# A change to a kernel

A Trainium2 kernel in raw Bass. Each change is traced through the code before it is run; then its result is given, and at the end why.

## The inputs

From the reference program:

~~~python
D_MODEL = 1024
BATCH = 1
SEQ = 256
DEPTH = 2
GRID_W = 64
CTX_LEN = 256
N_MIXERS = 3
CHUNK = 64
EPS = 1e-6
ALPHA = (2 * DEPTH) ** 0.25
BETA = (8 * DEPTH) ** -0.25
M_INNER = 2 * D_MODEL
M_HEADS = 4
M_DV = M_INNER // M_HEADS
M_DQK = M_DV // 2
M_CONV = 3
A_HEADS = 8
A_QLORA = 384
A_KVLORA = 256
A_DNOPE = 128
A_DROPE = 64
A_DV = 128
ROPE_BASE = 10000.0
Q_BLOCK = 128
G_HEADS = 4
G_DK = D_MODEL // (2 * G_HEADS)
G_DV = D_MODEL // G_HEADS
G_RANK = 16
G_TAU = 16.0
FFN_DIM = 2816
FFN_CONV = 3
D_MIX = D_MODEL
N_MIXERS_2 = 4
GROUP_W = D_MIX // N_MIXERS_2
N_PARTS = 10
D_IN = N_PARTS * GROUP_W
CONV_A_K = 31
DIFF_HEADS = 4
DIFF_DQK = GROUP_W // (2 * DIFF_HEADS)
DIFF_DV = 2 * DIFF_DQK
ROPE_HALF = DIFF_DQK // 2
CHUNK_2 = 128
SG_GROUPS = 4
SG_DIM = GROUP_W // SG_GROUPS
CONV_D_K = 3
D_FF = 4 * D_MODEL
_drawn_inputs = setup_inputs
def setup_inputs(seed=0):
    out = dict(first_inputs(seed))
    for name, value in second_inputs(seed + 1).items():
        if name != "x":
            out[name + "_2"] = value
    return out
def setup_inputs(seed=0):
    import zlib
    import numpy as np
    out = dict(_drawn_inputs(seed))
    spreads = {}
    factors = {'ada_b': 3.916,
     'ffn_conv_b': 8.0,
     'm_conv_b': 6.625,
     'm_norm_g': 8.0,
     'a_w_dq': 8.0,
     'a_q_norm': 8.0,
     'a_w_uq': 8.0,
     'a_w_dkv': 4.399,
     'a_kv_norm': 8.0,
     'a_w_ukv': 3.143,
     'a_w_out': 4.073,
     'conv_a_b_2': 8.0,
     'ln_a_g_2': 7.239,
     'ln_a_b_2': 64.0,
     'lam_q1_2': 3.938,
     'lam_k1_2': 5.672,
     'lam_q2_2': 8.0,
     'lam_k2_2': 8.0,
     'subln_g_2': 7.194,
     'sg_ln_g_2': 7.737,
     'sg_ln_b_2': 64.0,
     'sg_b_2': 7.562,
     'norm2_g_2': 3.477}
    for name, (base, spread) in spreads.items():
        noise = np.random.default_rng([zlib.crc32(name.encode()), seed]).standard_normal(out[name].shape)
        drawn = base * np.exp(spread * noise) if base else spread * noise
        out[name] = jnp.asarray(drawn.astype(out[name].dtype))
    for name, factor in factors.items():
        out[name] = (out[name] * factor).astype(out[name].dtype)
    return out
~~~

## The kernel

This version passes the check below. Parts that the changes do not touch are left out, as marked.

~~~python
import math
from contextlib import ExitStack
import numpy as np
import concourse.bass as bass
from concourse import mybir
F32 = mybir.dt.float32
F32R = mybir.dt.float32r
ALU = mybir.AluOpType
ACT = mybir.ActivationFunctionType
AX_X = mybir.AxisListType.X
P = 128
D = 1024
DT = D // P
CTX = 256
T = 512
LAT = slice(CTX, T)
# ... lines 17 to 19 left out
FFN_T = 22
MLA_H = 8
RING = 4
BANKS = 4
UNIT = 1024
# ... lines 25 to 28 left out
ADA_RING = 2
MLA_SCALE = 192 ** -0.5
DIFF_SCALE = 32 ** -0.5
ADA_PACE = {"og": (1, 1), "up": (0, 1), "v": (1, 1), "qk": (1, 1), "mo": (1, 1), "f1": (0, 1), "z0": (0, 1), "z1": (0, 1),
            "g0out0": (1, 1), "f0out0": (1, 1), "dq": (0, 1), "uqn": (0, 1),
            "uqr": (0, 1), "aout": (0, 1), "ukv": (1, 1), "g0out1": (1, 1)}
FRONT = {"f0in0": 2, "dkv": 1, "dkr": 1, "wo0": 2, "wo1": 2}
OUTER = 6
def halves(full):
    return [(slice(0, CTX), 1), (LAT, 0)] if full else [(LAT, 0)]
def rng(full):
    return slice(0, T) if full else LAT
# ... lines 41 to 49 left out
        self.order = order or range(row0, row0 + k_tiles)
        self.chunks = [list(range(k, min(k + self.kc, k_tiles))) for k in range(0, k_tiles, self.kc)]
        self.nch = len(self.chunks)
        self.tpg = 4 if token_major else self.width // P
        self.n_tiles = self.tpg * len(groups)
Z_TILES = ((2, 0), (2, 1), (0, 0), (1, 0), (0, 1), (1, 1), (6, 0), (6, 1), (7, 0), (7, 1), (8, 0), (8, 1), (9, 0), (9, 1),
           (5, 0), (5, 1))
# ... lines 57 to 62 stand in the diff
    return [(h, blocks) for h in range(4) for blocks in ([(0, 1)] if full else []) + [(2,), (3,)]]
def conv_taps():
    first = [(k, 0) for k in range(12)]
    both = [(k, j) for i in range(19) for k, j in ((i, 1), (12 + i, 0))]
    return first + both + [(k, 1) for k in range(19, 31)]
def plan():
    g256 = lambda n, at=0: [span(at + i * 256, width=256) for i in range(n)]
# ... lines 70 to 84 left out
    out += [Linear("dkv", "a_w_dkv", 8, [span(0, width=256)]),
# ... lines 86 to 93 left out
            Linear("aout", "a_w_out", 8, g256(4), full=False, freed_by="dve")]
# ... lines 95 to 166 left out
def two_stacks(nc, A):
    with ExitStack() as ctx:
# ... lines 169 to 171 left out
        def sem(name):
            if name not in sems:
                sems[name] = ctx.enter_context(nc.semaphore(name))
            return sems[name]
# ... lines 176 to 183 left out
        ident = sb("ident", [P, P])
# ... lines 185 to 187 left out
        small = sb("small", [P, 64])
# ... lines 189 to 193 left out
        X = xv[:, 0:8 * T].rearrange("p (t n) -> p t n", n=T)
        TMP = xv[:, 8 * T:16 * T].rearrange("p (t n) -> p t n", n=T)
# ... lines 196 to 235 left out
        with ExitStack() as st:
            vec2 = sb("vec2", [P, NV2], F32, st)
            h_hi = sb("h_hi", [P, 8, T], F32R, st)
            h_lo = sb("h_lo", [P, 8, T], F32R, st)
# ... lines 240 to 242 left out
            with ExitStack() as inner:
                ckv = sb("ckv", [P, 2, T], F32, inner)
# ... lines 245 to 249 left out
                qn = sb("qn", [P, 8, CTX], F32, inner)
                qr = sb("qr", [P, 4, CTX], F32, inner)
                kn = sb("kn", [P, 8, T], F32, inner)
                kr = sb("kr", [P, T], F32, inner)
                vm = sb("vm", [P, 4, D], F32, inner)
# ... lines 255 to 264 left out
                probs = sb("probs", [P, 2, 2, T], F32, inner)
                probs_t = sb("probs_t", [P, 4, T], F32, inner)
                drope = sb("drope", [P, 2, CTX], F32, inner)
                drot = sb("drot", [P, 2, P], F32, inner)
        PS = ctx.enter_context(nc.psum_tensor("PS", [P, 8, T], F32))
        block = ctx.enter_context(nc.Block())
        def w_slot(u):
# ... lines 272 to 279 stand in the diff
                               ("bg", small[0:4, 0:4]), ("lam", small[0:32, 56:64])):
                sp.dma_start(tile, A[name]).then_inc(sem("consts_in"), 16)
            sp.dma_start(cond_row, A["crow"][0:1, :]).then_inc(sem("crow_in0"), 16)
            for i in (4, 0, 5, 1, 6, 2, 7, 3):
                dst = (xv[:] if i < 4 else qk[:].rearrange("p t n -> p (t n)"))[:, (i % 4) * 2 * UNIT:(i % 4 + 1) * 2 * UNIT]
                sp.dma_start(dst, A["ada0"][i]).then_inc(sem(f"ada0_in{i}"), 16)
            ada_out = 0
            for u in range(len(UNITS)):
# ... lines 288 to 294 left out
                while ada_out < len(ADA_MACS) and (ada_out < ADA_RING or ADA_MACS[ada_out - ADA_RING][0] + RING - 1 <= u):
                    if ada_out >= ADA_RING:
                        sp.wait_ge(sem("ada_mac"), ada_steps(ada_out - ADA_RING + 1))
                    slot = ada_out % ADA_RING
                    sp.dma_start(ada_ring[:, slot, :], A["ada"][ada_out]).then_inc(sem(f"ada_in{slot}"), 16)
# ... lines 300 to 302 left out
        def _(pool):
            pool.wait_ge(sem("h_lo"), 8)
# ... lines 305 to 335 left out
            pool.wait_ge(sem("h_lo"), 8 * 3)
            pool.dma_start(X[:, :, 0:CTX], A["ctx2"]).then_inc(sem("ctx2_in"), 16)
            for l in range(2):
                pool.wait_ge(sem("tile_done"), LIN[f"kv{l}"].t0)
                for name, dst, src in (("drope", drope, A["drope"]), ("drot", drot, A["drot"]), ("sgw", sgw, A["sgw"][l])):
                    pool.dma_start(dst[:], src).then_inc(sem("mix_in"), 16)
# ... lines 342 to 345 left out
            pool.dma_start(A["out"], X[:, :, LAT]).then_inc(sem("out_done"), 16)
        @block.tensor
        def _(pe):
# ... lines 349 to 365 left out
            def linear(name, hi, lo, ready=(), each=None, behind=None, between=None):
# ... lines 367 to 370 left out
                for g in range(FRONT.get(name, 0), len(ph.groups)):
                    for c, ks in enumerate(ph.chunks):
# ... lines 373 to 375 left out
                        for m in range(ph.tpg):
# ... lines 377 to 380 left out
                            for kk, k in enumerate(ks):
                                if each and g == 0 and m == 0:
                                    pe.wait_ge(sem(each[0]), each[1] + k + 1)
# ... lines 384 to 404 left out
            def front(names, hi, lo, each):
# ... lines 406 to 423 left out
                for k in range(OUTER):
                    pe.wait_ge(sem(each[0]), each[1] + k + 1)
                    for ph, g, m in parts:
                        products(ph, g, m, k)
                for ph, g, m in parts:
                    for k in range(OUTER, 8):
                        if (ph, g, m) == parts[0]:
                            pe.wait_ge(sem(each[0]), each[1] + k + 1)
# ... lines 432 to 445 left out
            def residual_product(name, hi, lo, full, mean, **more):
                r = rng(full)
                if mean:
                    n, width = nln[0], T if full else CTX
                    def first_sum(g):
                        if g == 1:
                            pe.wait_ge(sem("tiles_added"), nacc[0] + 1)
                            pe.matmul(PS[:, 4, r], ones[:], MEAN[:, r], start=True, stop=True).then_inc(sem("shift_sum"), 1)
                    linear(name, hi, lo, behind=first_sum, **more)
                    nln[0] += 1
                    nacc[0] += 7
                    nsq[0] += 8
                    pe.wait_ge(sem("tiles_added"), nacc[0])
                    pe.matmul(PS[:, 4, r], ones[:], MEAN[:, r], start=True, stop=False)
                    pe.wait_ge(sem("var"), ncall[0])
                    ncall[0] += 1
                    pe.wait_ge(sem("sq_used"), nsq[0] - 1)
                    pe.matmul(PS[:, 5, r], ones[:], RSTD[:, r], start=True, stop=False)
                    pe.wait_ge(sem("free_dve"), LIN[name].free0 + 8)
                    pe.matmul(PS[:, 4, r], ones[:], X[:, 7, r], start=False, stop=True).then_inc(sem("xsum"), 1)
                    pe.wait_ge(sem("sq_made"), nsq[0])
                    pe.matmul(PS[:, 5, r], ones[:], SQ(nsq[0] - 1)[:, 0:width], start=False, stop=True).then_inc(sem("sq_used"), 1)
                else:
                    linear(name, hi, lo, **more)
                    pe.wait_ge(sem("var"), ncall[0])
                    ncall[0] += 1
                    nsq[0] += 8
                    pe.wait_ge(sem("sq_used"), nsq[0])
                    pe.matmul(PS[:, 5, r], ones[:], RSTD[:, r], start=True, stop=True).then_inc(sem("xsum"), 1)
                if name != "g1out1":
                    keep_busy(({True: 14, False: 8} if mean else {True: 14, False: 7})[full])
# ... lines 477 to 534 left out
            def head_scores(h):
# ... lines 536 to 538 left out
                for b in range(4):
                    if h:
                        pe.wait_ge(sem("pv_used"), 4 * h - 4 + (1, 1, 2, 3)[b])
                    bank, cols = score_span(b)
# ... lines 543 to 546 left out
            def turn_weights(h):
                for b in range(4):
# ... lines 549 to 553 left out
                    for s in range(2 if b < 2 else 4):
                        bank, at = ((4, 5, 3, 3)[s], b * P if s < 2 else (s - 2) * CTX + (b - 2) * P)
# ... lines 556 to 566 left out
            def turn_heads(h, banks):
# ... lines 568 to 570 left out
                for e in range(4):
                    if e == 3 and h < NH - 1:
                        pe.wait_ge(sem("wraw"), 8 * (h + 2))
                    for b in range(4):
                        mm = pe.transpose(PS[:, banks[e], b * P:(b + 1) * P], gated(h, b)[:, e * P:(e + 1) * P], ident[:])
# ... lines 576 to 592 left out
            residual_product("mout", *heads, True, True, ready=[("pv_used", 14)], each=("hs_lo", 0), between=behind_mout)
            def feed_forward(tag, full, n_h):
                mean, n = tag[0] == "f", 11 if tag[0] == "f" else 16
                if f"{tag}in0" in FRONT:
                    front((f"{tag}in0",), *hx(full), ("h_lo", 8 * n_h))
                    linear(f"{tag}in0", *hx(full))
                else:
                    linear(f"{tag}in0", *hx(full), each=("h_lo", 8 * n_h))
                linear(f"{tag}out0", *hid(full), each=("hid_lo", hid0[tag]))
                linear(f"{tag}in1", *hx(full))
                residual_product(f"{tag}out1", *hid(full), full, mean, each=("hid_lo", hid0[tag] + n))
            feed_forward("f0", True, 1)
            hl = (lambda k: h_hi[:, k, LAT], lambda k: h_lo[:, k, LAT])
            front(("dkv", "dkr"), *hx(True), ("h_lo", 16))
            sum_squares(2, 5, slice(0, T), ones[:], T)
            linear("dq", *hl)
            ckv_x = (lambda k: ckv_hi[:, k, :], lambda k: ckv_lo[:, k, :])
            sum_squares(3, 5, slice(0, CTX), ones[:], CTX)
            linear("ukn", *ckv_x, ready=[("c_lo", 2)])
            linear("ukv", *ckv_x)
            linear("uqn", lambda k: cq_hi[:, k, :], lambda k: cq_lo[:, k, :], ready=[("c_lo", 5)])
            linear("uqr", lambda k: cq_hi[:, k, :], lambda k: cq_lo[:, k, :])
            pe.wait_ge(sem("free_act"), LIN["uqr"].free0 + LIN["uqr"].n_tiles)
            pe.wait_ge(sem("arope_in"), 32)
            for i in range(5):
                src = kr[:, LAT] if i == 4 else qr[:, i, :]
                pe.matmul(PS[:, 4 + i // 2, (i % 2) * CTX:(i % 2 + 1) * CTX], arot[:], src, start=True, stop=True)\
                    .then_inc(sem("rot"), 1)
# ... lines 621 to 655 stand in the diff
                full = l == 0
                if l == 0:
                    pe.wait_ge(sem("var"), ncall[0])
                    pe.matmul(PS[:, 5, 0:CTX], ones[:], RSTD[:, 0:CTX], start=True, stop=True)
                    sum_squares(8, 5, LAT, ones[:], CTX)
                    keep_busy(12)
                linear(f"kv{l}", *hx(True), each=("h_lo", 8 * (4 + 2 * l)))
# ... lines 663 to 688 left out
                def rotation_product(bank, part, i):
                    pe.matmul(PS[:, bank, part * CTX:(part + 1) * CTX], drot[:, 0, :], z[:, i, LAT], start=True, stop=True)\
                        .then_inc(sem("rot"), 1)
                def keys_and_values():
                    pe.wait_ge(sem("free_act"), zp.free0)
                    pe.wait_ge(sem("lam_prod"), l + 1)
                    pe.matmul(PS[:, 6, 0:2], ones[0:32, :], small[0:32, 48:50], start=True, stop=True).then_inc(sem("lam_mm"), 1)
# ... lines 696 to 698 left out
                    for t in range(4):
                        for j in range(2):
                            at = (t % 2) * CTX + j * P
                            mm = pe.transpose(PS[:, 4 + t // 2, at:at + P], z[:, 8 + j, t * P:(t + 1) * P], ident[:])
# ... lines 703 to 722 left out
                def scores(i):
# ... lines 724 to 728 left out
                    pe.wait_ge(sem("att_e"), base + i)
# ... lines 730 to 735 left out
                    mm.then_inc(sem("att_s"), 1)
# ... lines 737 to 747 left out
                def values(h):
# ... lines 749 to 755 left out
                    mm.then_inc(sem("att_o"), 1)
# ... lines 757 to 830 left out
        def _(act):
            nsplit, nsq, nsd, chain = [0], [0], [0], [0]
            def split_to(n):
                while nsplit[0] < min(n, len(UNITS)):
# ... lines 835 to 839 left out
                    act.activation(w_hi[:, s, 0:w], raw[:, s, 0:w], ACT.Copy).then_inc(sem("w_hi"), 1)
# ... lines 841 to 849 left out
            def square(ap, width, bias=0.0):
                if nsq[0] >= 2:
                    act.wait_ge(sem("sq_used"), nsq[0] - 1)
                act.activation(SQ(nsq[0])[:, 0:width], ap, ACT.Square, bias=bias).then_inc(sem("sq_made"), 1)
                nsq[0] += 1
            def root(ap, bank, cols, count, xsum=None):
# ... lines 856 to 860 left out
                act.activation(ap, PS[:, bank, cols], ACT.Ln, scale=1.0 / count, bias=eps[:]).then_inc(sem("var"), 1)
                act.wait_ge(sem("var"), nsd[0])
                act.activation(ap, ap, ACT.Exp, scale=-0.5).then_inc(sem("rstd"), 1)
# ... lines 864 to 871 left out
            for half in range(2):
                act.wait_ge(sem("shift_mm"), half + 1)
                act.activation(shift_row[:, half * T:(half + 1) * T], PS[0:2, 4 + half, :], ACT.Copy).then_inc(sem("shift_row"), 1)
# ... lines 875 to 877 left out
                act.activation(h0_hi[:, t, :], MT[:, t, :], ACT.Copy).then_inc(sem("h_hi"), 1)
# ... lines 879 to 889 left out
            def up(i, t):
                act.wait_ge(sem("tile_done"), t + 1)
                act.activation(m_hi[:, i, :], PS[:, t % BANKS, :], ACT.Copy).then_inc(sem("up_hi"), 1)
# ... lines 893 to 897 left out
            def values(i, t):
# ... lines 899 to 902 left out
                act.activation(V[:, s, g * T:(g + 1) * T], PS[:, t % BANKS, :], ACT.Copy).then_inc(sem("free_act"), 1)
            phase("v", values)
            act.wait_ge(sem("gate_w_in"), 16)
            act.activation(gate_hi[:], gate_w[:], ACT.Copy).then_inc(sem("gate_whi"), 1)
            ph = LIN["qk"]
            for i in range(16):
                act.activation(m_hi[:, i, :], qk[:, i, :], ACT.Copy).then_inc(sem("xc_hi"), 1)
                if i % 4 == 3:
                    split_to(ph.u0 + LEAD + i // 4 + 1)
            def q_or_k(i, t):
# ... lines 913 to 917 left out
                if i == 5:
                    act.wait_ge(sem("gate_neg"), 1)
                    act.activation(gates[:, 4:6, :], gates[:, 4:6, :], ACT.Exp).then_inc(sem("gate_exp"), 1)
                    act.wait_ge(sem("gate_exp"), 1)
                    act.activation(gates[:, 4:6, :], gates[:, 4:6, :], ACT.Ln, bias=1.0).then_inc(sem("gate_ln"), 1)
                if i == 11:
                    act.wait_ge(sem("gate_g"), 1)
                    for d in range(2):
                        act.activation(rows[32 * d:32 * d + 4, :], gates[:, d, :], ACT.Copy).then_inc(sem("rows"), 1)
                if i == 13:
                    act.wait_ge(sem("gcol_t"), 1)
                    act.activation(wgt[:, 3872:3904], PS[:, 4, 32:64], ACT.Exp, scale=-1.0).then_inc(sem("floor"), 1)
# ... lines 930 to 950 left out
            def head_squares(h):
                for b in range(4):
# ... lines 953 to 955 left out
                    act.activation(WD[:, 0, (b % 3) * T:(b % 3 + 1) * T], gated(h, b), ACT.Square, accum_out=hsq[:, b:b + 1]).then_inc(sem("hsq"), 1)
                act.wait_ge(sem("hvar"), h + 1)
                act.activation(hrs, hrs, ACT.Sqrt).then_inc(sem("hsd"), 1)
            def head_norm(h):
                act.wait_ge(sem("hrs"), h + 1)
                for b in range(4):
                    act.activation(gated(h, b), gated(h, b), ACT.Identity, scale=hrs[:, b:b + 1]).then_inc(sem("hs_norm"), 1)
            def head_hi(h, banks):
                for e in range(4):
# ... lines 965 to 967 left out
                    act.activation(hs_hi(i), PS[:, banks[e], :], ACT.Identity, scale=vec1[:, g:g + 1]).then_inc(sem("hs_hi"), 1)
            og = LIN["og"]
            for h in range(NH):
# ... lines 971 to 978 left out
                for b in range(4):
                    lo, hi = w_span(b)
                    act.activation(WD[:, 0, lo:hi], WD[:, 0, lo:hi], ACT.Identity, scale=inv[:, 0, b:b + 1]).then_inc(sem("wscale"), 1)
# ... lines 982 to 985 left out
                for s in range(3):
                    act.activation(WD[:, 1, s * T:(s + 1) * T], PS[:, (4, 5, 3)[s], :], ACT.Copy).then_inc(sem("wt"), 1)
# ... lines 988 to 995 left out
            def centred(name, full, n, following=None):
# ... lines 997 to 1008 left out
                act.activation(TMP[:, 1, r], PS[:, 4, r], ACT.Square, scale=1.0 / D).then_inc(sem("d2"), 1)
# ... lines 1010 to 1013 left out
                act.activation(RSTD[:, r], RSTD[:, r], ACT.Ln, bias=eps[:]).then_inc(sem("var"), 1)
                act.wait_ge(sem("var"), nsd[0])
                act.activation(RSTD[:, r], RSTD[:, r], ACT.Exp, scale=-0.5).then_inc(sem("rstd"), 1)
            def h_tiles(n_h, full, chunk, par, following=None):
                for t in range(8):
# ... lines 1019 to 1021 left out
                    for i, (c, v) in enumerate(halves(full)):
                        ins = act.activation(h_hi[:, t, c], TMP[:, t % 4, c], ACT.Identity,
                                             bias=mod[:, par, 8 * chunk + t, v:v + 1])
                    ins.then_inc(sem("h_hi"), 1)
# ... lines 1026 to 1030 left out
            def residual_bias(n, t, cols, bias):
                act.wait_ge(sem("xn"), 8 * n + t + 1)
                act.activation(X[:, t, cols], X[:, t, cols], ACT.Identity, bias=bias).then_inc(sem("xb"), 1)
            def conv_ffn(tag, full, n):
                r = rng(full)
                for half in range(2):
                    ph = LIN[f"{tag}in{half}"]
                    split_to(ph.u0 + ph.nch + LEAD)
                    for f in range(11):
                        act.wait_ge(sem("free_dve"), ph.free0 + 2 * f + 1)
                        act.activation(TMP[:, 2 + f % 2, r], TMP[:, f % 2, r], ACT.Silu).then_inc(sem("sg"), 1)
                        split_to(ph.u0 + (f + 2) * ph.nch + LEAD)
                        act.wait_ge(sem("free_dve"), ph.free0 + 2 * f + 2)
                        act.activation(hid_hi[:, f, r], TMP[:, 4 + f % 2, r], ACT.Copy).then_inc(sem("hid_hi"), 1)
# ... lines 1045 to 1050 left out
            def mlp(tag, full):
                r = rng(full)
                for half in range(2):
                    ph = LIN[f"{tag}in{half}"]
                    base = hid0[tag] + 16 * half
                    def hi(i):
                        act.wait_ge(sem("prod"), base - 44 + i + 1)
                        act.activation(hid_hi[:, i, r], TMP[:, 4 + i % 2, r], ACT.Copy).then_inc(sem("hid_hi"), 1)
                    def relu(i, t):
# ... lines 1060 to 1062 left out
                        act.activation(TMP[:, i % 2, r], PS[:, t % BANKS, r], ACT.Relu).then_inc(sem("free_act"), 1)
# ... lines 1064 to 1074 left out
            for t in range(8):
                residual_bias(1, t, LAT, small[:, 32 + t:33 + t])
            def copy_to(aps, full=True):
                def evacuate(i, t):
                    act.wait_ge(sem("tile_done"), t + 1)
                    act.activation(aps(i), PS[:, t % BANKS, rng(full)], ACT.Copy).then_inc(sem("free_act"), 1)
                return evacuate
            phase("dkv", copy_to(lambda i: ckv[:, i, :]))
            for t in range(2):
                act.wait_ge(sem("free_act"), LIN["dkv"].free0 + t + 1)
                square(ckv[:, t, :], T)
            def c_hi(i):
                act.wait_ge(sem("c_made"), i + 1)
                dst, src = (ckv_hi[:, i, :], ckv[:, i, :]) if i < 2 else (cq_hi[:, i - 2, :], cq[:, i - 2, :])
                act.activation(dst, src, ACT.Copy).then_inc(sem("c_hi"), 1)
            phase("dkr", copy_to(lambda i: kr[:, :]))
# ... lines 1091 to 1096 left out
                square(cq[:, t, :], CTX)
            phase("ukn", copy_to(lambda i: kn[:, i, :]))
            root(MEAN[:, 0:CTX], 5, slice(0, CTX), 3 * P)
            for i in (2, 3, 4):
                c_hi(i)
            phase("ukv", copy_to(lambda i: vm[:, i % 4, (i // 4) * T:(i // 4 + 1) * T]))
            phase("uqn", copy_to(lambda i: qn[:, i, :], False))
# ... lines 1104 to 1132 stand in the diff
            centred("f1out1", False, 3)
            for t in range(8):
                act.wait_ge(sem("xn"), 24 + t + 1)
                square(X[:, t, LAT], CTX, vec1[:, V1["ln_b"] + 24 + t:V1["ln_b"] + 25 + t])
            def squares_behind(name, full):
                ph, r = LIN[name], rng(full)
                for g in range(5):
# ... lines 1140 to 1148 left out
            for l in range(2):
# ... lines 1150 to 1157 left out
                def probs_copy(i):
                    h, blocks = slots[i]
                    act.wait_ge(sem("att_t"), base + i + 1)
                    if h:
                        act.wait_ge(sem("att_o"), att0 + h)
                    nb = len(blocks)
                    act.activation(probs_t[:, 0:4 // nb, blocks[0] * P:(blocks[0] + nb) * P],
                                   PS[:, 7, :].rearrange("p (s q) -> p s q", q=nb * P), ACT.Copy).then_inc(sem("att_pt"), 1)
                def exponentials(i):
                    h, blocks = slots[i]
                    c = 8 + 16 * (i % 2)
                    act.wait_ge(sem("att_nb"), base + i + 1)
                    for x in range(len(blocks)):
                        for j in range(2):
                            e, cols = len(blocks) * j + x, slice(x * CTX, x * CTX + T // len(blocks))
                            ins = act.activation(probs[:, i % 2, j, cols], PS[:, 2 + j, cols], ACT.Exp, bias=small[:, c + 4 + e:c + 5 + e], scale=DIFF_SCALE,
                                                 accum_out=small[:, c + 8 + e:c + 9 + e])
                    ins.then_inc(sem("att_e"), 1)
# ... lines 1176 to 1183 left out
                def root_ln(ap, bank, count):
                    act.wait_ge(sem("sq_used"), nsq_after[nsd[0]])
                    nsd[0] += 1
                    act.activation(ap, PS[:, bank, r], ACT.Ln, scale=1.0 / count, bias=eps[:]).then_inc(sem("var"), 1)
                def root_exp(ap, k):
                    act.wait_ge(sem("var"), k)
                    act.activation(ap, ap, ACT.Exp, scale=-0.5).then_inc(sem("rstd"), 1)
                def y_hi(p):
# ... lines 1192 to 1195 left out
                    act.activation(h_hi[:, Y_ORDER[p], r], TMP[:, p % 4, r], ACT.Copy).then_inc(sem("y_hi"), 1)
                for i in range(16):
# ... lines 1198 to 1200 left out
                    act.activation(z[:, 2 * part + j, r], PS[:, i % 2, r], ACT.Copy).then_inc(sem("free_act"), 1)
# ... lines 1202 to 1208 left out
                    if i == 0:
# ... lines 1210 to 1214 left out
                        act.activation(small[:, 50:52], PS[:, 6, 0:2], ACT.Exp).then_inc(sem("lam_exp"), 1)
# ... lines 1216 to 1270 left out
                for j in range(2):
# ... lines 1272 to 1274 left out
                    act.activation(TMP[:, (5 + j) % 4, r], conv[:, j, r], ACT.Silu, bias=vec2[:, b:b + 1],
                                   scale=vec2[:, g:g + 1]).then_inc(sem("conv_y"), 1)
# ... lines 1277 to 1285 left out
        def _(dve):
# ... lines 1287 to 1312 left out
            def chained():
                chain[0] += 1
                return chain[0]
# ... lines 1316 to 1327 left out
            def mean(count, cols):
                nmean[0] += 1
                dve.wait_ge(sem("xsum"), nmean[0])
                dve.tensor_scalar(MEAN[:, cols], PS[:, 4, cols], 1.0 / count, None, ALU.mult).then_inc(sem("dve_chain"), 1)
                dve.wait_ge(sem("dve_chain"), chained())
            def modulation(layer, lo, hi, nv=2, gains=()):
# ... lines 1334 to 1343 left out
                bias = vec[:, at + lo:at + hi].rearrange("p (m v) -> p m v", v=1).broadcast_to([P, hi - lo, nv])
                dve.tensor_tensor(mod[:, par, lo:hi, 0:nv], sums, bias, ALU.add).then_inc(sem("mod_read"), 1)
                nmod[0] += 1
                dve.wait_ge(sem("mod_read"), nmod[0])
                for chunk in (1, 4):
                    if lo <= 8 * chunk < hi:
                        scale = mod[:, par, 8 * chunk:8 * chunk + 8, 0:nv]
                        dve.tensor_scalar(scale, scale, 1.0, None, ALU.add).then_inc(sem("dve_chain"), 1)
                        dve.wait_ge(sem("dve_chain"), chained())
# ... lines 1353 to 1355 left out
                            dve.tensor_tensor(scale, scale, gain, ALU.mult).then_inc(sem("dve_chain"), 1)
                            dve.wait_ge(sem("dve_chain"), chained())
            def affine(par, chunk, col, nv):
                scale, shift = (mod[:, par, 8 * c:8 * c + 8, 0:nv] for c in (chunk + 1, chunk))
                gain, bias = (vec1[:, V1[name] + col:V1[name] + col + 8] for name in ("ln_g", "ln_b"))
# ... lines 1361 to 1364 left out
                    dve.tensor_tensor(out, a, b, op).then_inc(sem("dve_chain"), 1)
                    dve.wait_ge(sem("dve_chain"), chained())
                for at, v in ((24, gain), (32, bias)):
                    dve.tensor_scalar(small[:, at:at + 8], v, ALPHA, None, ALU.mult).then_inc(sem("dve_chain"), 1)
                    dve.wait_ge(sem("dve_chain"), chained())
# ... lines 1370 to 1384 left out
                dve.wait_ge(sem("h_hi"), t + 1)
                dve.tensor_tensor(h0_lo[:, t, :], MT[:, t, :], h0_hi[:, t, :].bitcast(F32), ALU.subtract)\
                    .then_inc(sem("h_lo"), 1)
# ... lines 1388 to 1407 left out
                    dve.tensor_scalar(dst, src, taps[1], bias, ALU.mult, ALU.add).then_inc(sem("dve_chain"), 1)
                    dve.wait_ge(sem("dve_chain"), chained())
                else:
                    dve.tensor_scalar(dst, src, taps[1], None, ALU.mult).then_inc(sem("dve_chain"), 1)
                    dve.wait_ge(sem("dve_chain"), chained())
                dve.scalar_tensor_tensor(out=d[:, :, 1:], in0=s[:, :, 0:CTX - 1], scalar=taps[0], in1=d[:, :, 1:],
                                         op0=ALU.mult, op1=ALU.add).then_inc(sem("dve_chain"), 1)
                dve.wait_ge(sem("dve_chain"), chained())
# ... lines 1416 to 1420 left out
                    ins.then_inc(sem("dve_chain"), 1)
                    dve.wait_ge(sem("dve_chain"), chained())
# ... lines 1423 to 1430 left out
                    dve.wait_ge(sem("h_lo"), 8)
# ... lines 1432 to 1455 left out
                dve.tensor_scalar(gates[:, 4:6, :], gates[:, 2:4, :], -1.0, None, ALU.mult).then_inc(sem("dve_chain"), 1)
                dve.wait_ge(sem("dve_chain"), chained())
# ... lines 1458 to 1460 left out
                dve.tensor_scalar(gates[:, 2:4, :], gates[:, 2:4, :], 0.0, None, ALU.min).then_inc(sem("dve_chain"), 1)
                dve.wait_ge(sem("dve_chain"), chained())
                dve.tensor_tensor(gates[:, 2:4, :], gates[:, 2:4, :], gates[:, 4:6, :], ALU.subtract)\
                    .then_inc(sem("dve_chain"), 1)
                dve.wait_ge(sem("dve_chain"), chained())
# ... lines 1466 to 1468 left out
                        dve.tensor_tensor_scan(d, s, s, 0.0, op, ALU.bypass).then_inc(sem("dve_chain"), 1)
                        dve.wait_ge(sem("dve_chain"), chained())
                        return
                    dve.tensor_tensor_scan(d[:, 0:CTX][:, ::-1], s[:, 0:CTX][:, ::-1], s[:, 0:CTX][:, ::-1], 0.0, op, ALU.bypass)\
                        .then_inc(sem("dve_chain"), 1)
                    dve.wait_ge(sem("dve_chain"), chained())
                    dve.tensor_tensor_scan(d[:, LAT][:, ::-1], s[:, LAT][:, ::-1], s[:, LAT][:, ::-1], d[:, 0:1], op, ALU.bypass)\
                        .then_inc(sem("dve_chain"), 1)
                    dve.wait_ge(sem("dve_chain"), chained())
# ... lines 1478 to 1502 left out
            def head_weights(h):
                for i in range(8):
# ... lines 1505 to 1507 left out
                    bank, cols = score_span(b)
                    dve.wait_ge(sem("wsel"), 8 * h + i + 1)
                    dve.wait_ge(sem("scores"), 4 * h + max(b + 1, 2))
                    dve.scalar_tensor_tensor(out=WD[:, d, lo + first:hi], in0=WD[:, d, lo + first:hi], scalar=1.0,
                                             in1=PS[:, bank, cols][:, first:], op0=ALU.min, op1=ALU.mult,
                                             accum_out=den[:, d, b:b + 1]).then_inc(sem("wraw"), 1)
# ... lines 1514 to 1516 left out
                    .then_inc(sem("dve_chain"), 1)
                dve.wait_ge(sem("dve_chain"), chained())
                dve.tensor_tensor(den, den, floor[:, :, :, h], ALU.max).then_inc(sem("dve_chain"), 1)
                dve.wait_ge(sem("dve_chain"), chained())
                dve.reciprocal(inv, den).then_inc(sem("inv"), 1)
# ... lines 1522 to 1528 left out
            def head_gated(h):
# ... lines 1530 to 1536 left out
                dve.reciprocal(hrs, hrs).then_inc(sem("hrs"), 1)
# ... lines 1538 to 1549 left out
            dve.tensor_scalar(X[:, :, :], X[:, :, :], ALPHA, None, ALU.mult).then_inc(sem("dve_chain"), 1)
            dve.wait_ge(sem("dve_chain"), chained())
            nacc, nln = [0], [0]
            def residual(name, full, par, chunk, adds=None):
# ... lines 1554 to 1560 left out
                def shifted():
                    dve.wait_ge(sem("shift_sum"), n_ln + 1)
                    dve.tensor_scalar(TMP[:, 0, r], PS[:, 4, r], 1.0 / (2 * P), None, ALU.mult).then_inc(sem("dve_chain"), 1)
                    dve.wait_ge(sem("dve_chain"), chained())
                    for j in range(4, 8):
                        dve.tensor_tensor(X[:, j, r], X[:, j, r], TMP[:, 0, r], ALU.subtract).then_inc(sem("presub"), 1)
                    dve.wait_ge(sem("free_dve"), done + 4)
                    for j in range(4):
                        dve.tensor_tensor(X[:, j, r], X[:, j, r], TMP[:, 0, r], ALU.subtract).then_inc(sem("xp"), 1)
# ... lines 1570 to 1608 left out
            def h_tiles(n_h, full, par, chunk, n_ln=None, following=None):
                def lo(t):
                    dve.wait_ge(sem("h_hi"), 8 * n_h + t + 1)
# ... lines 1612 to 1614 left out
                    ins.then_inc(sem("h_lo"), 1)
                for t in range(8):
                    if t >= 4:
                        dve.wait_ge(sem("h_lo"), 8 * n_h + t - 3)
# ... lines 1619 to 1631 left out
            def less_mean(t, r):
                dve.tensor_tensor(X[:, t, r], X[:, t, r], MEAN[:, r], ALU.subtract).then_inc(sem("xd"), 1)
            def centred(full, n_ln):
# ... lines 1635 to 1637 left out
                dve.scalar_tensor_tensor(out=RSTD[:, r], in0=PS[:, 5, r], scalar=1.0 / D, in1=TMP[:, 1, r],
                                         op0=ALU.mult, op1=ALU.subtract).then_inc(sem("lvar"), 1)
# ... lines 1640 to 1646 left out
            def conv_ffn(tag, layer, full):
                r = rng(full)
                for half in range(2):
# ... lines 1650 to 1656 left out
                    for f in range(11):
# ... lines 1658 to 1660 left out
                        bias = col(vec1, V1["ffn_conv_b"] + layer * FFN_T + tile)
# ... lines 1662 to 1690 left out
            for t in range(8):
                residual_scale(t, LAT, small[:, 24 + t:25 + t])
# ... lines 1693 to 1695 left out
            def c_lo(i):
                dve.wait_ge(sem("c_hi"), i + 1)
                dst, src, hi = (ckv_lo, ckv, ckv_hi) if i < 2 else (cq_lo, cq, cq_hi)
                j = i if i < 2 else i - 2
                dve.tensor_tensor(dst[:, j, :], src[:, j, :], hi[:, j, :].bitcast(F32), ALU.subtract).then_inc(sem("c_lo"), 1)
            for t in range(2):
                dve.scalar_tensor_tensor(out=ckv[:, t, :], in0=ckv[:, t, :], scalar=col(vec1, V1["a_kv_norm"] + t),
# ... lines 1703 to 1715 left out
            def rotate(i, n, n0, ap, table, bank):
                dve.wait_ge(sem("rot"), n0 + min(i // 2 * 2 + 2, n))
                tmp = TMP[:, i, 0:CTX]
                dve.tensor_tensor(tmp, PS[:, bank + i // 2, (i % 2) * CTX:(i % 2 + 1) * CTX], table[:, 1, :], ALU.mult)
                dve.tensor_tensor(ap, ap, table[:, 0, :], ALU.mult).then_inc(sem("dve_chain"), 1)
                dve.wait_ge(sem("dve_chain"), chained())
                dve.tensor_tensor(ap, ap, tmp, ALU.add).then_inc(sem("roped"), 1)
            for i in range(5):
                rotate(i, 5, 0, kr[:, LAT] if i == 4 else qr[:, i, :], arope, 4)
            dve.wait_ge(sem("roped"), 5)
            def context_square(t):
                sq0 = nsq_after[3]
                dve.wait_ge(sem("sq_made"), sq0 + t + 1)
                if t > 1:
                    dve.wait_ge(sem("sq_used"), sq0 + t)
                first = SQ(sq0)[:, 0:CTX] if t == 1 else RSTD[:, 0:CTX]
# ... lines 1732 to 1758 stand in the diff
            affine(1, 3, 16, 1)
            centred(False, 2)
            h_tiles(3, False, 1, 3, 2)
            conv_ffn("f1", 1, False)
            dve.wait_ge(sem("vec2_in"), 16)
            modulation(2, 0, 48, gains=(V2["norm1_g_2"], V2["norm2_g_2"]))
            centred(False, 3)
            for t in range(2, 8):
                less_mean(t, LAT)
            for t in range(8):
                dve.wait_ge(sem("xd"), 24 + t + 1)
                residual_scale(t, LAT, col(vec1, V1["ln_g"] + 24 + t))
            for t in range(8):
                dve.wait_ge(sem("sq_made"), nsq_after[nvar[0]] - 8 + t + 1)
                dve.tensor_scalar(X[:, t, LAT], X[:, t, LAT], col(vec1, V1["ln_b"] + 24 + t), None, ALU.add)\
# ... lines 1774 to 1779 left out
            def mlp(tag, full, par):
                r = rng(full)
                for half in range(2):
                    name = f"{tag}in{half}"
                    base = hid0[tag] + 16 * half
                    def lo(i):
                        dve.wait_ge(sem("hid_hi"), base + i + 1)
                        dve.tensor_tensor(hid_lo[:, i, r], TMP[:, 4 + i % 2, r], hid_hi[:, i, r].bitcast(F32), ALU.subtract)\
                            .then_inc(sem("hid_lo"), 1)
                    def square_relu(i, t):
                        dve.wait_ge(sem("free_act"), LIN[name].free0 + i + 1)
                        dve.wait_ge(sem("hid_lo"), base + i - 1)
                        dve.tensor_tensor(TMP[:, 4 + i % 2, r], TMP[:, i % 2, r], TMP[:, i % 2, r], ALU.mult)\
# ... lines 1793 to 1799 left out
            for l in range(2):
# ... lines 1801 to 1815 left out
                def gated_linear_unit(j):
                    dve.wait_ge(sem("sig"), 2 * l + j + 1)
                    dve.tensor_tensor(glu[:, j, seqs, 15:15 + CTX], segments(z[:, j, r]), segments(z[:, 2 + j, r]), ALU.mult)\
                        .then_inc(sem("dve_chain"), 1)
                    dve.wait_ge(sem("dve_chain"), chained())
                def convolve(count):
                    for _ in range(min(count, len(taps))):
                        k, j = taps.pop(0)
                        dst, src = segments(conv[:, j, r]), glu[:, j, seqs, k:k + CTX]
# ... lines 1825 to 1833 left out
                def turned(i, bank, part, n_rot):
# ... lines 1835 to 1837 left out
                    dve.tensor_tensor(ap, ap, drope[:, 0, :], ALU.mult).then_inc(sem("dve_chain"), 1)
                    dve.wait_ge(sem("dve_chain"), chained())
                    dve.tensor_tensor(ap, ap, tmp, ALU.add).then_inc(sem("roped"), 1)
                def lambdas():
                    dve.wait_ge(sem("lam_exp"), l + 1)
                    dve.tensor_tensor(small[:, 52:53], small[:, 51:52], small[:, 50:51], ALU.subtract).then_inc(sem("dve_chain"), 1)
                    dve.wait_ge(sem("dve_chain"), chained())
                    dve.tensor_scalar(small[:, 53:54], small[:, 52:53], -lam_init, None, ALU.add).then_inc(sem("lam"), 1)
                    dve.tensor_scalar(small[:, 54:55], col(vec2, V2["subln_g_2"] + l), 1.0 - lam_init, None, ALU.mult)\
                        .then_inc(sem("dve_chain"), 1)
                    dve.wait_ge(sem("dve_chain"), chained())
                    dve.wait_ge(sem("lam"), l + 1)
                def maxima(i):
                    c, nb = 8 + 16 * (i % 2), len(slots[i][1])
                    dve.wait_ge(sem("att_s"), base + i + 1)
                    dve.tensor_reduce(small[:, c:c + 2 * nb], PS[:, 2:4, :].rearrange("p a (b k) -> p (a b) k", b=nb), AX_X, ALU.max)\
                        .then_inc(sem("dve_chain"), 1)
                    dve.wait_ge(sem("dve_chain"), chained())
                    dve.tensor_scalar(small[:, c + 4:c + 4 + 2 * nb], small[:, c:c + 2 * nb], -DIFF_SCALE, None, ALU.mult)\
                        .then_inc(sem("att_nb"), 1)
                def factors(i):
                    c, nb = 8 + 16 * (i % 2), len(slots[i][1])
                    dve.wait_ge(sem("att_e"), base + i + 1)
                    dve.reciprocal(small[:, c + 12:c + 12 + 2 * nb], small[:, c + 8:c + 8 + 2 * nb]).then_inc(sem("dve_chain"), 1)
                    dve.wait_ge(sem("dve_chain"), chained())
                    second = small[:, c + 12 + nb:c + 12 + 2 * nb]
                    dve.tensor_scalar(second, second, small[:, 53:54], None, ALU.mult).then_inc(sem("att_r"), 1)
# ... lines 1865 to 1873 left out
                def out_tile(j):
                    dve.wait_ge(sem("att_o"), att0 + 2 * j + 2)
# ... lines 1876 to 1888 left out
                def short_conv(j):
                    out = y_slot(1 + j)
                    dve.tensor_tensor(z[:, 16 + j, r], z[:, 16 + j, r], z[:, 18 + j, r], ALU.mult).then_inc(sem("dve_chain"), 1)
                    dve.wait_ge(sem("dve_chain"), chained())
# ... lines 1893 to 1899 left out
                dve.memset(glu[:].rearrange("p j s n -> p (j s n)"), 0.0).then_inc(sem("dve_chain"), 1)
                dve.wait_ge(sem("dve_chain"), chained())
                for i in range(16):
# ... lines 1903 to 1927 left out
                    if i == 8:
                        mean(CTX, r)
                        for j in range(2):
                            dve.tensor_tensor(z[:, 12 + j, r], z[:, 12 + j, r], MEAN[:, r], ALU.subtract).then_inc(sem("n2_xc"), 1)
                    if i == 10:
                        out_tile(0)
                    if i == 13:
                        rstd()
                        y_diff(0)
                        for j in range(2):
                            dve.wait_ge(sem("sg_mm"), 2 * l + j + 1)
                            bias = sgb[:, j, :].rearrange("p (c q) -> p c q", c=1).broadcast_to([P, n // P, P])
# ... lines 1940 to 1944 left out
                    if i == 14:
                        mean(CTX, r)
                        for j in range(2):
                            dve.tensor_tensor(conv[:, j, r], conv[:, j, r], MEAN[:, r], ALU.subtract).then_inc(sem("n2_xc"), 1)
# ... lines 1949 to 1999 left out
def kernel(**inputs):
# ... lines 2001 to 2013 left out
    shift, scale = a["ada_w"][0][:, :D], a["ada_w"][0][:, D:2 * D]
# ... lines 2015 to 2057 left out
~~~

## The check

Each version is built for the chip and then run in the instruction-level simulator with its race detector on. The run must end, and the outputs must be finite and agree with the reference within bounds. A version can fail by a data race, a semaphore race, a deadlock, NaN or inf, wrong values, a read of memory that it has not written, or a refusal by the build. The simulator fills memory that was never written with NaN and refuses most reads of bytes that still belong to an earlier tile.

## Change 1, to the kernel above

~~~diff
--- before.py
+++ after.py
@@ -57,6 +57,7 @@
 Y_ORDER = (2, 6, 7, 4, 5, 0, 1, 3)
 TURN_AT = ((3, 4, 5, 6, 7, 8, 9, 10, 11, 12, 13, 14), (4, 6, 7, 9, 10, 12, 13, 14))
 SCORE_AT = tuple((2,) + at[:-1] for at in TURN_AT)
+ATT_BANK, ATT_TMP, ATT_COL = (0, 1, 6), (0, 1, 6), (8, 16, 0)
 GROUP_SUM_AT = (11, 12)
 LN_EXP = "natural_log_exp_and_others"
 def att_slots(full):
@@ -272,8 +273,10 @@
             return u % RING
         def SQ(n):
             return TMP[:, 4 + n % 2]
-        def scale_of(i, j):
-            return TMP[:, 4 + i % 2, j * P:(j + 1) * P]
+        def out_bank(h):
+            return 7 if h == MLA_H - 1 else 2 + h % 2
+        def turned_probs(h):
+            return ckv if h % 2 else TMP[:, 2:4, :]
         @block.sync
         def _(sp):
             for name, tile in (("cond", cond[:]), ("ones", ones[:]), ("ident", ident[:]), ("vec1", vec1[:]),
@@ -621,35 +624,37 @@
             pe.wait_ge(sem("roped"), 5)
             def mla_scores(i):
                 h, tt = divmod(i, 2)
-                if i - 1 > 0:
-                    pe.wait_ge(sem("att_e"), i - 1)
+                bank = ATT_BANK[i % 3]
+                if i > 2:
+                    pe.wait_ge(sem("att_e"), i - 2)
                 b = 64 * (h % 2)
-                pe.matmul(PS[:, i % 2, :], qn[:, h, tt * P:(tt + 1) * P], kn[:, h, :], start=True, stop=False)
-                pe.matmul(PS[:, i % 2, :], qr[b:b + 64, h // 2, tt * P:(tt + 1) * P], kr[b:b + 64, :],
+                pe.matmul(PS[:, bank, :], qn[:, h, tt * P:(tt + 1) * P], kn[:, h, :], start=True, stop=False)
+                pe.matmul(PS[:, bank, :], qr[b:b + 64, h // 2, tt * P:(tt + 1) * P], kr[b:b + 64, :],
                           start=False, stop=True).then_inc(sem("att_s"), 1)
             def mla_values(h):
                 pe.wait_ge(sem("att_pt"), 2 * h + 2)
                 if h > 1:
                     pe.wait_ge(sem("o_lo"), h - 1)
                 for s in range(4):
-                    mm = pe.matmul(PS[:, 2 + h % 2, 0:CTX], vm[:, s, h * P:(h + 1) * P],
-                                   TMP[:, 2 + s // 2, (s % 2) * CTX:(s % 2 + 1) * CTX], start=(s == 0), stop=(s == 3))
+                    mm = pe.matmul(PS[:, out_bank(h), 0:CTX], vm[:, s, h * P:(h + 1) * P],
+                                   turned_probs(h)[:, s // 2, (s % 2) * CTX:(s % 2 + 1) * CTX], start=(s == 0), stop=(s == 3))
                 mm.then_inc(sem("att_o"), 1)
             mla_scores(0)
+            mla_scores(1)
             for i in range(16):
-                if i < 15:
-                    mla_scores(i + 1)
+                if i < 14:
+                    mla_scores(i + 2)
                 pe.wait_ge(sem("att_p"), i + 1)
                 if i - 1 > 0:
                     pe.wait_ge(sem("att_pt"), i - 1)
                 for s in range(4):
-                    mm = pe.transpose(PS[:, 4 + i % 2, s * P:(s + 1) * P], TMP[:, i % 2, s * P:(s + 1) * P], ident[:])
+                    mm = pe.transpose(PS[:, 4 + i % 2, s * P:(s + 1) * P], TMP[:, ATT_TMP[i % 3], s * P:(s + 1) * P], ident[:])
                 mm.then_inc(sem("att_t"), 1)
-                if i and i % 2 == 0:
-                    mla_values(i // 2 - 1)
+                if i > 2 and i % 2:
+                    mla_values((i - 3) // 2)
             mla_values(7)
             nsq[0] += 8
-            residual_product("aout", *hl, False, True, ready=[("o_lo", 8)])
+            residual_product("aout", *hl, False, True, ready=[("att_e", 16), ("o_lo", 7)], each=("o_lo", 0))
             feed_forward("f1", False, 3)
             item = [16]
             for l in range(2):
@@ -1104,29 +1109,31 @@
             phase("uqr", copy_to(lambda i: qr[:, i, :], False))
             def att_copy(i):
                 act.wait_ge(sem("att_t"), i + 1)
-                if i // 2 > 0:
-                    act.wait_ge(sem("att_o"), i // 2)
-                dst = TMP[:, 2:4, :].rearrange("p a (b q) -> p (a b) q", q=CTX)[:, :, (i % 2) * P:(i % 2 + 1) * P]
+                if i // 2 > 1:
+                    act.wait_ge(sem("att_o"), i // 2 - 1)
+                dst = turned_probs(i // 2).rearrange("p a (b q) -> p (a b) q", q=CTX)[:, :, (i % 2) * P:(i % 2 + 1) * P]
                 act.activation(dst, PS[:, 4 + i % 2, :].rearrange("p (s q) -> p s q", s=4), ACT.Copy)\
                     .then_inc(sem("att_pt"), 1)
             def o_hi(h):
                 act.wait_ge(sem("att_o"), h + 1)
-                act.activation(h_hi[:, h, LAT], PS[:, 2 + h % 2, 0:CTX], ACT.Copy).then_inc(sem("o_hi"), 1)
+                act.activation(h_hi[:, h, LAT], PS[:, out_bank(h), 0:CTX], ACT.Copy).then_inc(sem("o_hi"), 1)
             only_split("uqr")
             for i in range(16):
                 act.wait_ge(sem("att_nb"), i + 1)
-                c = 8 * (i % 2)
-                act.activation(TMP[:, i % 2, :], PS[:, i % 2, :], ACT.Exp, bias=small[:, 8 + c:9 + c], scale=MLA_SCALE,
-                               accum_out=small[:, 9 + c:10 + c]).then_inc(sem("att_e"), 1)
-                if i:
-                    att_copy(i - 1)
-                if i >= 3 and i % 2:
-                    o_hi((i - 3) // 2)
+                c = ATT_COL[i % 3]
+                act.activation(TMP[:, ATT_TMP[i % 3], :], PS[:, ATT_BANK[i % 3], :], ACT.Exp, bias=small[:, c:c + 1], scale=MLA_SCALE,
+                               accum_out=small[:, c + 1:c + 2]).then_inc(sem("att_e"), 1)
+                if i > 1:
+                    att_copy(i - 2)
+                if i >= 5 and i % 2:
+                    o_hi((i - 5) // 2)
                 if i == 1:
                     act.wait_ge(sem("ctx2_in"), 16)
                 if i % 2:
                     square(X[:, i // 2, 0:CTX], CTX)
+            att_copy(14)
             att_copy(15)
+            o_hi(6)
             o_hi(7)
             layer_norm("aout", 2, False, 3, 3, 1)
             conv_ffn("f1", False, 2)
@@ -1732,27 +1739,31 @@
                 dve.tensor_tensor(RSTD[:, 0:CTX], first, SQ(sq0 + t)[:, 0:CTX], ALU.add)\
                     .then_inc(sem("sq_used"), 2 if t == 1 else 1)
             def mla_probs(i):
-                c = 8 * (i % 2)
+                c, slot = ATT_COL[i % 3], ATT_TMP[i % 3]
                 dve.wait_ge(sem("att_e"), i + 1)
-                dve.reciprocal(small[:, 11 + c:12 + c], small[:, 9 + c:10 + c]).then_inc(sem("dve_chain"), 1)
+                dve.reciprocal(small[:, c + 3:c + 4], small[:, c + 1:c + 2]).then_inc(sem("dve_chain"), 1)
                 dve.wait_ge(sem("dve_chain"), chained())
-                dve.tensor_scalar(TMP[:, i % 2, :], TMP[:, i % 2, :], small[:, 11 + c:12 + c], None, ALU.mult)\
+                dve.tensor_scalar(TMP[:, slot, :], TMP[:, slot, :], small[:, c + 3:c + 4], None, ALU.mult)\
                     .then_inc(sem("att_p"), 1)
             def o_lo(h):
                 dve.wait_ge(sem("o_hi"), h + 1)
-                dve.tensor_tensor(h_lo[:, h, LAT], PS[:, 2 + h % 2, 0:CTX], h_hi[:, h, LAT].bitcast(F32), ALU.subtract)\
+                dve.tensor_tensor(h_lo[:, h, LAT], PS[:, out_bank(h), 0:CTX], h_hi[:, h, LAT].bitcast(F32), ALU.subtract)\
                     .then_inc(sem("o_lo"), 1)
-            for i in range(16):
-                c = 8 * (i % 2)
-                dve.wait_ge(sem("att_s"), i + 1)
-                dve.tensor_reduce(small[:, 10 + c:11 + c], PS[:, i % 2, :], AX_X, ALU.max).then_inc(sem("dve_chain"), 1)
-                dve.wait_ge(sem("dve_chain"), chained())
-                dve.tensor_scalar(small[:, 8 + c:9 + c], small[:, 10 + c:11 + c], -MLA_SCALE, None, ALU.mult)\
-                    .then_inc(sem("att_nb"), 1)
-                mla_probs(i)
+            for i in range(17):
+                if i < 16:
+                    c = ATT_COL[i % 3]
+                    dve.wait_ge(sem("att_s"), i + 1)
+                    dve.tensor_reduce(small[:, c + 2:c + 3], PS[:, ATT_BANK[i % 3], :], AX_X, ALU.max).then_inc(sem("dve_chain"), 1)
+                    dve.wait_ge(sem("dve_chain"), chained())
+                    dve.tensor_scalar(small[:, c:c + 1], small[:, c + 2:c + 3], -MLA_SCALE, None, ALU.mult)\
+                        .then_inc(sem("att_nb"), 1)
+                if i:
+                    mla_probs(i - 1)
+                if i >= 5 and i % 2:
+                    o_lo((i - 5) // 2)
                 if i >= 3 and i % 2:
-                    o_lo((i - 3) // 2)
                     context_square(i // 2)
+            o_lo(6)
             o_lo(7)
             dve.wait_ge(sem("xb"), 16)
             residual("aout", False, 1, 2, "tiles")
~~~

### Trace

1. The hunks, in order.
- Constants: `ATT_BANK` (0,1,6), `ATT_TMP` (0,1,6), `ATT_COL` (8,16,0).
- `scale_of` goes. `out_bank(h)` gives 2,3,2,3,2,3,2 and then 7. `turned_probs(h)` gives TMP 2:4 for even heads and `ckv` for odd heads.
- PE: scores are issued two ahead into three banks with wait `att_e` i-2. Transposes read `TMP[ATT_TMP]`. Values come one item later, at odd i from 3. `aout` gets `ready` att_e 16 and o_lo 7, plus `each` on `o_lo`.
- ACT: `att_copy` lags by two and waits `att_o` i//2-1. `o_hi` starts at i=5. Tail: copies 14 and 15, then `o_hi` 6 and 7.
- DVE: 17 trips, `mla_probs` lags by one, `o_lo` starts at i=5, tail `o_lo` 6 and 7. `context_square` keeps its trips.

2. Score banks. Does scores(i) overwrite a bank still being read? Scores(3) writes bank 0 after `pe.wait_ge(sem("att_e"), i - 2)` = 1, so exp(0) is complete. The reduce of item 0 came before `att_nb` 1, which exp(0) awaited. Scores(8) goes to bank 6 and waits att_e 6, which is exp(5), the last user of bank 6. Scores(15) goes to bank 0 and waits 13, which is exp(12). Bank 6 previously held the fifth rotation product (`4 + i // 2`, i=4), read by DVE in `rotate`. Scores follow `pe.wait_ge(sem("roped"), 5)`, and each final add is issued after a `dve_chain` wait behind that read. Banks 0 to 3 were drained by the `free_act` wait after `uqr`. Closed.

3. TMP slots. Exp(3) writes TMP 0; has transpose(0) finished? ACT trip 2 ran `att_copy(0)`, which waited att_t 1. In general trip i-1 ran `att_copy(i-3)`, which waited att_t i-2, the transpose of the slot's last item. The DVE scaling in place came before that transpose through att_p. Slot 6 is apart from the turned probabilities in 2:4, from SQ in 4 and 5, and from the rotation temporaries 0 to 4. Whether another engine has scratch in slot 6 at this time would be in left-out lines; no printed line does.

4. Small columns. Sets are 8..11, 16..19 and 0..3. Columns 0..3 on partitions 0..3 held `bg`, the gate bias of the first mixer, whose gate work on the printed lines lies long before. Bias column c is rewritten by DVE at trip i after `mla_probs(i-2)` waited att_e i-1, past exp(i-3). Accumulator c+1 is rewritten by exp(i) after att_nb i+1, and DVE read it in `mla_probs(i-3)`, at trip i-2. Column c+3 is written by a reciprocal and read after `chained()`. The bias is read by ACT only after `att_nb`. All four values are ordered across engines.

5. Turned probabilities. `ckv` is [P, 2, T] F32, the same shape and dtype as `TMP[:, 2:4, :]`, and `vm` is F32. Are its old readers done when att_copy(2) writes it? The last of them are `c_hi` on ACT itself and `c_lo` on DVE; PE waited `c_lo` 2 for `ukn`, and att_t 3 comes after that. Reuse: copy 4 (head 2) waits att_o 1, values(0), the last reader of TMP 2:4. Copy 6 (head 3) waits att_o 2, values(1), the last reader of `ckv`. Copy 14 (head 7) waits att_o 6, values(5). The access `turned_probs(...).rearrange` is called on `ckv` without `[:]`, while other printed uses index first. What `sb` returns is left out, and the programming model writes `tensor.rearrange` directly. This remains a small open risk.

6. Transpose banks 4 and 5. Transpose(2) waits att_pt 1 and transpose(15) waits 14, which is att_copy(13), the last reader of bank 5. The first ones follow `roped` 5, past the rotation reads. Closed.

7. Progress, first trips. PE issues scores 0, 1 and 2, then waits att_p 1. DVE trip 0 gives att_nb 1; trip 1 gives att_nb 2 and then probs(0) after exp(0). PE transposes 0; at i=1 scores(3) waits att_e 1; att_p 2 needs DVE trip 2, whose att_s 3 exists. ACT trip 2 needs att_nb 3 and att_t 1. At i=3 PE issues scores(5), transposes item 3 and runs values(0) with att_pt 2, from ACT trip 3 (att_nb 4, att_t 2). DVE trip 3 ends with `context_square(1)` waiting on the second square, at the end of ACT trip 3, which needs nothing later of DVE beyond att_nb 4, already given.

8. A middle trip. At i=7 values(2) waits att_pt 6 from ACT trip 7 and o_lo 1 from DVE trip 5. ACT trip 7 runs exp(7), att_copy(5) with att_t 6 from PE i=5, and o_hi(1) with att_o 2 from values(1) at PE i=5. DVE trip 7 emits att_nb 8 before it waits in `o_lo(1)`. Exp(7) needs scores(7), issued at PE i=5. No cycle appears.

9. Last trips. ACT trip 15: exp(15), copy 13 with att_t 14, o_hi(5) with att_o 6 from PE i=13, and the square. DVE trip 15: att_nb 16, probs(14), `o_lo(5)`, `context_square(7)`; trip 16: probs(15), giving att_p 16. PE i=15: transpose, then values(6) with att_pt 14 and o_lo 5. Values(7) waits att_pt 16 from the two tail copies and o_lo 6, given by DVE trip 15. Tail o_hi(6), o_hi(7), o_lo(6), o_lo(7) follow. All 16 copies and eight heads are covered, so no item is lost or doubled.

10. Squares. Square k waits sq_used sq0+k-1. `context_square(1)` adds 2, and later ones add one, so after t the count is sq0+t+1. Square 7 at trip 15 needs sq0+6, given by `context_square(5)` at trip 11. Order is unchanged, closed.

11. Output banks and `aout`. Head h, from 2 to 6, reuses the bank of head h-2 after `o_lo` h-1. Can `aout` begin while head 7 is unread? Its tiles use t % 4, banks 0 to 3. Bank 0 was last read by exp(15), bank 1 by exp(13), both covered by att_e 16; banks 2 and 3 by o_lo of heads 6 and 5, covered by o_lo 7. Head 7 sits in bank 7, so ACT and DVE reads of it meet no PE write there, as the PSUM page of the Trainium skill demands per bank and quadrant. `o_lo(7)` waits o_hi 8, so the two readers do not collide either. The contraction step k=7 is held by `pe.wait_ge(sem(each[0]), each[1] + k + 1)` = 8 on the first tile; later tiles follow it on PE if group 0, m=0 spans all k first. With `ph.chunks`, m=1 of an earlier chunk uses only k values already awaited. Closed.

12. After the attention. Bank 4 is next written by `first_sum`, after att_pt 16. `residual` writes TMP after `o_lo(7)`, which follows att_o 8 and so all reads of turned probabilities. ACT's layer norm follows o_hi(7). If the ACT split of `aout` weights comes only then, PE waits on w_split while ACT needs only att_o 8, already signalled: no cycle.

13. Weighing. No printed line gives a race, a lost count or a cycle. The riskiest new access is the early `aout` write into banks 0 to 3 and its read of head 7, closed by `ready=[("att_e", 16), ("o_lo", 7)]` with `each=("o_lo", 0)` and by bank 7 in `out_bank`. What remains open is `ckv.rearrange`, unseen use of slot 6, and unseen use of `scale_of`. The forecast is a pass.

Verdict before the run: it passes the check (chance of passing: 83 in 100).

### Result

The version passed the check. It also gave the right result on a Trainium2 chip.

## Why change 1 passed

A near version failed with a data race:

~~~text
PsumBankConflict: PSUM bank conflict (core 0): Activation READ(PS) and the earlier PE WRITE(PS) both use PSUM bank 2, partitions 0-31, and nothing orders them: the earlier instruction is PE instruction #5121 and engine Activation is only synchronized with PE instructions through #5106.
Prior Instruction I-7219 :  PE Matmult out=[dt.float32@PS_set+1280:[[4096, 128], [1, 256]]] in=[dt.float32r@h_lo_set+1792:[[4096, 128], [1, 256]], dt.float32r@w_hi_set+768:[[4096, 128], [1, 128]]] start_tensor_calc=False stop_tensor_calc=False tile_size=(128, 128) tile_position=(0, 0) 
[cut]
~~~

From that version to this one:

~~~diff
--- before.py
+++ after.py
@@ -274,4 +274,6 @@
         def SQ(n):
             return TMP[:, 4 + n % 2]
+        def out_bank(h):
+            return 7 if h == MLA_H - 1 else 2 + h % 2
         def turned_probs(h):
             return ckv if h % 2 else TMP[:, 2:4, :]
@@ -635,5 +637,5 @@
                     pe.wait_ge(sem("o_lo"), h - 1)
                 for s in range(4):
-                    mm = pe.matmul(PS[:, 2 + h % 2, 0:CTX], vm[:, s, h * P:(h + 1) * P],
+                    mm = pe.matmul(PS[:, out_bank(h), 0:CTX], vm[:, s, h * P:(h + 1) * P],
                                    turned_probs(h)[:, s // 2, (s % 2) * CTX:(s % 2 + 1) * CTX], start=(s == 0), stop=(s == 3))
                 mm.then_inc(sem("att_o"), 1)
@@ -653,5 +655,5 @@
             mla_values(7)
             nsq[0] += 8
-            residual_product("aout", *hl, False, True, ready=[("att_e", 16)], each=("o_lo", 0))
+            residual_product("aout", *hl, False, True, ready=[("att_e", 16), ("o_lo", 7)], each=("o_lo", 0))
             feed_forward("f1", False, 3)
             item = [16]
@@ -1115,5 +1117,5 @@
             def o_hi(h):
                 act.wait_ge(sem("att_o"), h + 1)
-                act.activation(h_hi[:, h, LAT], PS[:, 2 + h % 2, 0:CTX], ACT.Copy).then_inc(sem("o_hi"), 1)
+                act.activation(h_hi[:, h, LAT], PS[:, out_bank(h), 0:CTX], ACT.Copy).then_inc(sem("o_hi"), 1)
             only_split("uqr")
             for i in range(16):
@@ -1746,5 +1748,5 @@
             def o_lo(h):
                 dve.wait_ge(sem("o_hi"), h + 1)
-                dve.tensor_tensor(h_lo[:, h, LAT], PS[:, 2 + h % 2, 0:CTX], h_hi[:, h, LAT].bitcast(F32), ALU.subtract)\
+                dve.tensor_tensor(h_lo[:, h, LAT], PS[:, out_bank(h), 0:CTX], h_hi[:, h, LAT].bitcast(F32), ALU.subtract)\
                     .then_inc(sem("o_lo"), 1)
             for i in range(17):
~~~

The riskiest point is `aout` starting before the last heads have been copied out. Its tiles use banks 0 to 3, which also held scores and head outputs. The PSUM page gives the rule: two engines must not use one bank and quadrant at once, even at different columns.

In the near version, `aout` waited only for `att_e` 16 and then, per k, for `o_lo` k+1. The named matmul writes PS+1280, which is bank 2 from column 256 (`LAT`). It reads `h_lo` at 1792, which is k=3, so only `o_lo` 4 had been asked there. `mla_values(7)` had already waited for `o_lo` 6, so heads 0 to 5 were read. Head 6, in bank 2, was not. The Activation read is likely `o_hi(6)`. ACT is synchronized through #5106. Four matmuls of head 7 and eleven more reach #5121, the second k=3 product if each k takes three.

Now `("o_lo", 7)` holds the first tile until both ACT and DVE have read head 6. `out_bank` moves head 7 from bank 3 to bank 7, so those reads do not meet `aout` writes, and k=7 still waits for `o_lo` 8. The version passed in the simulator and on the chip.

The trace in hindsight. Step 11 decided it: "banks 2 and 3 by o_lo of heads 6 and 5, covered by o_lo 7", with head 7 in bank 7. Recounts agree: scores(15) waits `att_e` 13, copy 14 waits `att_o` 6, values(7) waits `att_pt` 16 and `o_lo` 6, and square 7 needs sq0+6.

Step 3 (other use of slot 6), step 5 (`ckv.rearrange` without an index) and step 11 (chunk order, tile banks) rested partly on left-out lines. The pass settles that `ckv.rearrange` builds and that no unseen slot 6 use or leftover `scale_of` broke this run. The trace did not examine earlier users of bank 7.

To carry over. When a following product is started early with per-k waits on its operands, check separately that every PSUM bank it writes has been read out by all engines, because an operand wait for k=0 says nothing about a later head's output in the same bank at other columns.
